# A change to a kernel

A Trainium2 kernel in raw Bass. Each change is traced through the code before it is run; then its result is given, and at the end why.

## The inputs

From the reference program:

~~~python
D_MODEL = 1024
BATCH = 1
SEQ = 512
DEPTH = 2
DEC_BATCH = 8
DEC_SEQ = 8
PAST_LEN = 2048
PAGE_SIZE = 128
HEAD_DIM = 64
N_HEADS = D_MODEL // HEAD_DIM
SCALE = HEAD_DIM ** -0.5
H_A = N_HEADS // 2
KV_A = 2
G_A = H_A // KV_A
H_IDX = 8
D_IDX = 64
DSA_TOPK = 256
H_B = N_HEADS - H_A
DILATIONS = ((128, 1), (512, 4), (2048, 16))
B_WIN = max(w for w, _ in DILATIONS)
H_C = N_HEADS
KV_C = 2
G_C = H_C // KV_C
CMP_STRIDE = 16
CMP_LEN = 2 * CMP_STRIDE
SEL_BLOCK = 64
SEL_TOPK = 16
C_WIN = 512
SEL_BONUS = 1e3
D_FF = 2816
CONV_W = 3
N_BUCKETS = 32
T5_MAX_DIST = 128
ALPHA = (2 * DEPTH) ** 0.25
BETA = (8 * DEPTH) ** -0.25
LN_EPS = 1e-5
N_AB = (DEPTH + 1) // 2
N_C = DEPTH // 2
Q_BLOCK = 128
NSA_Q_BLOCK = 32
NEG_INF = -1e30
AB_SPLITS = (H_A * HEAD_DIM, KV_A * HEAD_DIM, KV_A * HEAD_DIM, H_IDX * D_IDX, D_IDX, H_IDX,
             H_B * HEAD_DIM, H_B * HEAD_DIM, H_B * HEAD_DIM)
AB_COLS = sum(AB_SPLITS)
C_COLS = sum(C_SPLITS)
B_BUF = min(B_WIN, PAST_LEN)
~~~

The reference program's inputs, by name, type and shape:

~~~text
x_prompt: float32 [1, 512, 1024]
x_sample: float32 [8, 8, 1024]
cache_a_kv: float32 [1, 160, 128, 2, 2, 64]
cache_a_kidx: float32 [1, 160, 128, 64]
cache_c_kv: float32 [1, 160, 128, 4, 2, 64]
state_b_kv: float32 [1, 8, 2048, 2, 8, 64]
state_c_kv: float32 [1, 8, 512, 2, 2, 64]
state_ffn: float32 [2, 8, 2, 5632]
page_table: int32 [8, 16]
rel_bias: float32 [32, 16]
w_in_ab: float32 [1, 1024, 2888]
w_out_ab: float32 [1, 1024, 1024]
w_in_c: float32 [1, 1024, 1840]
w_out_c: float32 [1, 1024, 1024]
phi_pe: float32 [1, 2, 32, 64]
phi_w1: float32 [1, 2, 32, 64, 64]
phi_b1: float32 [1, 2, 64]
phi_w2: float32 [1, 2, 64, 64]
ln1_g: float32 [2, 1024]
ln1_b: float32 [2, 1024]
ln2_g: float32 [2, 1024]
ln2_b: float32 [2, 1024]
ffn_up: float32 [2, 1024, 5632]
ffn_conv_w: float32 [2, 3, 5632]
ffn_conv_b: float32 [2, 5632]
ffn_down: float32 [2, 2816, 1024]
~~~

## The kernel

This version passes the check below. Parts that the changes do not touch are left out, as marked.

~~~python
from contextlib import ExitStack, contextmanager
import concourse.bass as bass
import numpy as np
from concourse import mybir
F32 = mybir.dt.float32
BF16 = mybir.dt.bfloat16
F32R = mybir.dt.float32r
I32 = mybir.dt.int32
ALU = mybir.AluOpType
ACT = mybir.ActivationFunctionType
AX_X = mybir.AxisListType.X
P = 128
D = 1024
KC = D // P
SEQ = 512
NQ = SEQ // P
NB, NS = 8, 8
TS = NB * NS
T = SEQ + TS
TH = T // 2
TILES = [(i * P, P) for i in range(NQ)] + [(SEQ, TS)]
NT = len(TILES)
PAST = 2048
# ... lines 24 to 27 left out
NCH = PAST // STRIDE
N_HEADS = 16
# ... lines 30 to 32 left out
B_WINDOWS = ((128, 1), (512, 4), (2048, 16))
# ... lines 34 to 36 left out
N_SEL = 33
SEL_TOP = 16
SEL_BONUS = 1e3
D_FF = 2816
NF = D_FF // P
# ... lines 42 to 51 left out
TA_K, TA_V, TA_KI, TA_W, TB_K, TB_V, TAB = 0, 128, 256, 320, 328, 840, 1352
TC_G, TC = 768, 816
FAR = 2056
LV = FAR + P
LU = SEQ + 2 * P
KIND_FULL, KIND_WIN, KIND_DIL = 0, 1, 2
# ... lines 58 to 81 stand in the diff
    def __init__(self, nc, p, io, keep, dram):
        self.nc, self.io, self.keep, self.dram = nc, io, keep, dram
        self.onehot = p.sb("onehot", [32, self.W])
        self.table = p.sb("table", [32, N_HEADS])
        self.base = p.sb("base", [N_HEADS, self.W])
        self.vec = p.sb("vec", [N_HEADS, 3, self.W])
        self.rep8 = p.sb("rep8", [P, 1], I32)
        self.pages = p.sb("pages", [P, NB], I32)
        self.x_in = [p.sem(f"x_in{t}") for t in range(NT)]
        (self.ident_in, self.buckets_in, self.mask_in, self.loaded, self.turned, self.high, self.low, self.base_ready, self.base_out,
         self.vec_done, self.stored, self.iota_done, self.rem_done, self.rows_done) = (p.sem(n) for n in (
             "ident_in", "buckets_in", "mask_in", "loaded", "turned", "x_high", "x_low", "base_ready", "base_out", "vec_done",
             "tables_stored", "iota_done", "rem_done", "rows_done"))
        self.ranges = [(c, min(512, self.W - c)) for c in range(0, self.W, 512)]
    def sync_first(self, sp):
        keep, io = self.keep, self.io
# ... lines 98 to 113 left out
        keep = self.keep
# ... lines 115 to 133 left out
    def views(self, n, banks):
        t, half = divmod(n, 2)
        lo, m = TILES[t]
        part = (slice(0, P), slice(4 * half, 4 * half + 4), slice(lo, lo + m))
        return banks[n % 4][:, :].rearrange("p (k c) -> p k c", k=4)[:, :, 0:m], self.keep.xh[part], self.keep.xl[part]
    def scalar(self, act, banks):
        io, keep = self.io, self.keep
# ... lines 141 to 144 left out
        for name, held in keep.consts.items():
# ... lines 146 to 150 left out
    def vector(self, dve, tables, banks):
# ... lines 152 to 154 left out
        for n in range(self.FILLS):
            source, high, low = self.views(n, banks)
# ... lines 157 to 159 left out
        keep = self.keep
# ... lines 161 to 176 left out
def low_part(dve, low, whole, high):
    return dve.tensor_tensor(low, whole, high.bitcast(F32), ALU.subtract)
def split_product(pe, out, wh, wl, xh, xl, first, last):
    for weights, moving, start, stop in ((wh, xh, first, False), (wh, xl, False, False), (wl, xh, False, last)):
        for o, x in zip(out, moving):
            done = pe.matmul(o, weights, x, start=start, stop=stop)
# ... lines 183 to 196 stand in the diff
        high, low, stored = p.sem("w_high"), p.sem("w_low"), p.sem("stored")
        done, copied0, copied1 = p.sem("done"), p.sem("copied0"), p.sem("copied1")
        st_free = [p.sem(f"st_free{i}") for i in range(4)]
        wv = w_in.rearrange("(k p) n -> p k n", p=P)
        zero_set = p.sem("zero_set")
        setup = None if setup_of is None else Setup(nc, p, *setup_of)
        first_banks, second_banks = [pair[0] for pair in acc], [pair[1] for pair in acc]
        blocks = 4 * loops
        rest_blocks = [(2 * loops * 256, P), (2 * loops * 256 + P, P), (groups * 256, tail)]
        block = p.body.enter_context(nc.Block())
        @block.sync
# ... lines 208 to 217 stand in the diff
                sp.dma_start(w[:, s, :, 0:cw], wv[:, :, c0:c0 + cw]).then_inc(w_loaded[s], 16)
            if late_loads is not None:
                late_loads(sp)
            if setup is not None:
                setup.sync_last(sp)
                sp.wait_ge(zero_set, 1)
            for dst, src in late_stores:
                sp.dma_start(dst, src).then_inc(stored, 16)
            if late_stores:
                sp.wait_ge(stored, 16 * len(late_stores))
# ... lines 228 to 240 left out
        def _(pe):
# ... lines 242 to 246 left out
            with pe.Fori(0, loops) as i:
                for s in range(2):
                    pe.wait_ge(low, i * 2 + (s + 3))
                    for j in range(2):
                        column_block(pe, i * 4 + 2 * s + j, s, j * P, 2 * s + j)
            pe.wait_ge(low, 2 * loops + 3)
            for j in range(2):
# ... lines 254 to 261 stand in the diff
            dve.wait_ge(high, g + 1)
            low_part(dve, wl[:, s, :, :], w[:, s, :, :], wh[:, s, :, :]).then_inc(low, 1)
        @block.scalar
        def _(act):
            if setup is not None:
# ... lines 267 to 269 left out
            def evacuate(n, i, slot, row, m):
                act.wait_ge(done, n + 5)
                act.wait_ge(st_free[slot], i * 16 + 16)
                act.copy(stage[0:m, slot, 0:TH], acc[slot][0][0:m, 0:TH]).then_inc(copied0, 1)
                act.wait_ge(copied0, n + 5)
# ... lines 275 to 281 stand in the diff
                        evacuate(i * 4 + 2 * s + j, i, 2 * s + j, i * 512 + (2 * s + j) * P, P)
                    split_high(act, i * 2 + (s + 2), i + 1, s)
            for r, (c0, m) in enumerate(rest_blocks):
                evacuate(blocks + r, loops, r, c0, m)
# ... lines 286 to 288 left out
        def _(dve):
            dve.sem_inc(low, 2)
# ... lines 291 to 307 left out
def token_major_phase(nc, name, hT, pieces, tok, stores, keep):
    chunks = [(r0 + o, min(P, n - o), c0 + o) for r0, n, c0 in pieces for o in range(0, n, P)]
    with phase(nc, name) as p:
        rows = p.sb("rows", [P, len(chunks), T])
# ... lines 312 to 347 left out
class PromptSelection:
    ROUNDS = DSA_TOP_PROMPT // 8
    def __init__(self, p, pscore, bias):
        self.pscore, self.bias = pscore, bias
        self.score = p.sb("score", [P, NQ - 1, SEQ])
        self.best = p.sb("best", [P, 2, 8])
        self.loaded, self.picked, self.marked, self.biased = (p.sem(n) for n in ("score_in", "picked", "marked", "biased"))
    def load(self, sp):
        for i in range(1, NQ):
            L = (i + 1) * P
            sp.dma_start(self.score[:, i - 1, 0:L], self.pscore[:, i - 1, 0:L]).then_inc(self.loaded, 16)
# ... lines 359 to 378 left out
        loaded, dot_done, relu_done, summed, stored = (p.sem(n) for n in ("loaded", "dot_done", "relu_done", "summed", "stored"))
# ... lines 380 to 423 left out
def prompt_attention_phase(nc, name, branches, pairs, hT, vec_up, tok, keep, tok_loads=(), sel_bias=None):
# ... lines 425 to 442 left out
        logit_ready, shifted_ready, probs_ready, turned, copied, out_ready, weighed, scaled, mixed, k_scaled = (p.sem(n) for n in names)
# ... lines 444 to 602 left out
    def __init__(self, p, score):
        self.score = score
        self.best = p.sb("best", [TS, 2, 8])
        self.picked, self.marked = p.sem("picked"), p.sem("marked")
# ... lines 607 to 623 left out
        part = p.sb("part", [16, 2, NCH * 8])
# ... lines 625 to 643 left out
        halves = [(b, f) for b in range(NB) for f in range(2)]
# ... lines 645 to 763 left out
        first = (kind * N_HEADS + h0) * LV + FAR - PAST - q + lo
        sp.dma_start(dst[q:(heads - 1) * NS + q + 1:NS, :], bass.AP(tensor=vec.tensor, offset=first, ap=[[LV, heads], [1, n]])).then_inc(done, 16)
class SampleAInputs:
    def __init__(self, nc, ctx, keep):
        def sb(name, shape):
            return ctx.enter_context(nc.sbuf_tensor(f"sa_{name}", shape, F32))
        self.kv = sb("kv0", [P, STRIDE * 256])
        self.nat = sb("nat", [P, LS])
        self.q = sb("q", [HD, H_A, TS])
        self.k_new = sb("k_new", [P, TS])
        self.v_new = sb("v_new", [NS, NB, P])
        self.loaded, self.t_in = keep.sa_loaded, keep.sa_t_in
    def load(self, sp, hT, vec, new_kv):
        sp.dma_start(self.q[:, :, :], hT[A_Q:A_Q + H_A * HD, SEQ:T].rearrange("(h e) t -> e h t", e=HD)).then_inc(self.loaded, 16)
        sp.dma_start(self.k_new[:, :], hT[A_K:A_K + P, SEQ:T]).then_inc(self.loaded, 16)
        sp.dma_start(self.v_new[:, :, :], new_kv[:, :, P:2 * P].rearrange("b q c -> q b c")).then_inc(self.loaded, 16)
        for s in range(2):
            for t in range(NS):
                first = KIND_FULL * N_HEADS * LV + FAR - PAST - t
                sp.dma_start(self.nat[s * TS + t:s * TS + (H_A - 1) * NS + t + 1:NS, :],
                             bass.AP(tensor=vec.tensor, offset=first, ap=[[LV, H_A], [1, LS]])).then_inc(self.t_in, 16)
# ... lines 785 to 796 left out
        k_new, v_new, q, nat, loaded, t_in = pre.k_new, pre.v_new, pre.q, pre.nat, pre.loaded, pre.t_in
# ... lines 798 to 989 left out
def sample_b_phase(nc, hT, vec, state, new_kv, cache_a_kv, new_a_kv, score, sa_in, keep):
    R = P
    NT_K = 10
    L = NT_K * P + NS
    ROWS = 2 * NS
    with phase(nc, "sb") as p:
# ... lines 996 to 1027 left out
        def load(sp, dst, b, col, done):
            chunks = state[b].rearrange("(g r) c -> g r c", r=STRIDE)
            sp.dma_start(dst[:, b % 2, 0:8, :], chunks[:, 0:8, col:col + 512]).then_inc(done, 16)
            late = bass.AP(tensor=state.tensor, offset=(b * PAST + 96 * STRIDE + 8) * D + col,
                           ap=[[STRIDE * D, 32], [2 * D, 4], [D, 2], [1, 512]])
            sp.dma_start(dst[:, b % 2, 8:10, :], late).then_inc(done, 16)
# ... lines 1034 to 1060 left out
        def _(pe):
# ... lines 1062 to 1093 left out
            def values(b):
# ... lines 1095 to 1098 left out
                for t in range(NT_K + 1):
                    for m in range(4):
                        cols = slice(m * P, (m + 1) * P)
                        value = v[:, b % 2, t, cols] if t < NT_K else v_new[:, b % 2, cols]
# ... lines 1103 to 1185 left out
class Norm:
    def __init__(self, p, keep):
        self.keep = keep
        self.stats = p.sb("stats", [P, NT, 2, 6])
        self.mv = p.sb("mv", [P, NT, 2])
        self.rstd = p.sb("rstd", [P, NT])
        self.g = p.sb("g", [P, D])
        self.b = p.sb("b", [P, D])
        self.params_in = p.sem("params_in")
        self.stat, self.aggr, self.root, self.inv, self.gained, self.normed = (
            p.sem(n) for n in ("stat", "aggr", "root", "inv", "gained", "normed"))
        self.turned, self.high, self.low = p.sem("x_turned"), p.sem("x_high"), p.sem("x_low")
    def load(self, sp, g, b):
        for dst, src in ((self.g, g), (self.b, b)):
            sp.dma_start(dst[:, :], src[None, :].to_broadcast([P, D])).then_inc(self.params_in, 16)
# ... lines 1201 to 1226 left out
    def wait(self, e, t):
        e.wait_ge(self.normed, t + 1)
# ... lines 1229 to 1239 left out
    def high_part(self, act, t, banks):
        lo, w = TILES[t]
        for half in range(2):
            n = 2 * t + half
            act.wait_ge(self.turned, n + 1)
            act.copy(self.keep.xh[:, 4 * half:4 * half + 4, lo:lo + w],
                     banks[n % 2][:, :].rearrange("p (k c) -> p k c", k=4)[:, :, 0:w]).then_inc(self.high, 1)
    def low_part(self, dve, t, banks):
        lo, w = TILES[t]
        for half in range(2):
            n = 2 * t + half
            dve.wait_ge(self.high, n + 1)
# ... lines 1252 to 1261 stand in the diff
        ml = p.sb("ml", [P, MT], F32R)
        w_in = [p.sem(f"w_in{k}") for k in range(KC)]
        product, summed, high, low = (p.sem(n) for n in ("product", "summed", "high", "low"))
        acc = [p.ps(f"acc{i}", [P, 512]) for i in range(6)]
        tps = [p.ps(f"tps{i}", [P, 512]) for i in range(2)]
        norm = Norm(p, keep)
        block = p.body.enter_context(nc.Block())
# ... lines 1269 to 1271 left out
        def _(sp):
            for k in range(KC):
                if k >= 4:
# ... lines 1275 to 1280 stand in the diff
                for k in range(KC):
                    if group[0] == 0:
                        pe.wait_ge(low, 2 * k + 3)
                    for t in group:
                        tile = slice(k * T + t * P, k * T + (t + 1) * P)
                        for h in range(2):
# ... lines 1287 to 1289 left out
                            cols, o = slice(h * 512, (h + 1) * 512), acc[n % 6][:, :]
# ... lines 1291 to 1317 left out
        def _(dve):
# ... lines 1319 to 1326 left out
            for group in groups:
                for t in group:
                    m = TILES[t][1]
                    for h in range(2):
# ... lines 1331 to 1333 left out
                        dve.scalar_tensor_tensor(out=x, in0=x, scalar=ALPHA, in1=acc[n % 6][0:m, :], op0=ALU.mult, op1=ALU.add).then_inc(summed, 1)
# ... lines 1335 to 1341 left out
                for t in group:
                    norm.offset(dve, t)
                    if t >= 2:
# ... lines 1345 to 1350 stand in the diff
    LAST = PAST - NS - STEPS * ROWS
    BATCHES = NB // 2
    ISSUES = BATCHES * (STEPS + 1) + BATCHES
    def __init__(self, io, half, copied):
        self.src_b, self.dst_b, self.src_c, self.dst_c = io["state_b_kv"], io["o_s_b_kv"], io["state_c_kv"], io["o_s_c_win"]
        self.batches, self.copied, self.before = range(half * NB // 2, (half + 1) * NB // 2), copied, half * 16 * self.ISSUES
    def step(self, e, i):
        for b in self.batches:
            e.dma_start(self.dst_b[b, bass.ds(i * self.ROWS, self.ROWS), :],
                        self.src_b[b, bass.ds(i * self.ROWS + NS, self.ROWS), :]).then_inc(self.copied, 16)
    def rest(self, e):
        done = self.ROWS * self.STEPS
        for b in self.batches:
            e.dma_start(self.dst_b[b, done:PAST - NS, :], self.src_b[b, NS + done:PAST, :]).then_inc(self.copied, 16)
# ... lines 1365 to 1371 stand in the diff
    NR = 2 + 2 * NB
    LOOPS = NF // 2
# ... lines 1374 to 1380 stand in the diff
        hh, hl = (t[:, :, :].rearrange("p k t -> p (k t)")[:, 0:6 * PD].rearrange("p (s f t) -> p s f t", s=3, f=2) for t in (keep.xh, keep.xl))
        ext = p.sb("ext", [P, 4, EXT])
        scratch = keep.mixT[:, :, :].rearrange("p k t -> p (k t)")
# ... lines 1384 to 1390 stand in the diff
        par_slot = p.sb("par_slot", [P, 4, 4])
        prevT = p.sb("prevT", [P, 2 * NF, 2 * NB])
        tailT = p.sb("tailT", [P, 2 * NF, NR])
        acc = [p.ps(f"acc{i}", [P, 512]) for i in range(4)]
        acc2 = [p.ps(f"acc2_{i}", [P, 512]) for i in range(4)]
        w_in = [p.sem(f"w_in{i}") for i in range(2)]
        wd_in = [p.sem(f"wd_in{i}") for i in range(4)]
        (rows_in, par_turned, par_out, prefix_in, zeroed, up_done, main_out, small_out, tails_out, conv1, conv2, conv3, gelu_done,
         hid_done, wd_used, tail_turned, tail_out, product, summed, stored) = (p.sem(n) for n in (
             "rows_in", "par_turned", "par_out", "prefix_in", "zeroed", "up_done", "main_out", "small_out", "tails_out", "conv1",
             "conv2", "conv3", "gelu_done", "hid_done", "wd_used", "tail_turned", "tail_out", "product", "summed", "stored"))
        w_high, w_low, d_high, d_low = (p.sem(n) for n in ("w_high", "w_low", "d_high", "d_low"))
        tail_stored = [p.sem(f"tail_stored{i}") for i in range(2)]
        norm = Norm(p, keep)
        wv = w_up.rearrange("(k p) n -> p k n", p=P)
        last_of_half = NF // 2 - 1
        down_acc = acc + [acc2[0]]
# ... lines 1408 to 1420 stand in the diff
                if n == 0:
                    sp.wait_ge(w_low, 2 + NF)
                if n >= 4:
# ... lines 1424 to 1429 stand in the diff
                    sp.dma_start(y[0][0, t * P:(t + 1) * P, :], keep.xtok[:, t, :]).then_inc(stored, 16)
                norm.wait(sp, NT - 1)
# ... lines 1432 to 1434 left out
        def _(pool):
            pool.memset(ext[:, :, 0:2], 0.0).then_inc(zeroed, 1)
            pool.wait_ge(zeroed, 1)
            pool.sem_inc(tails_out, 8)
            pool.wait_ge(par_out, 3)
            with pool.Fori(0, LOOPS) as i:
                for e in range(4):
                    n = i * 4 + e
                    blk = i * 2 + (e % 2 + (e // 2) * NF)
# ... lines 1444 to 1447 left out
                for e in range(4):
                    n = i * 4 + e
                    blk = i * 2 + (e % 2 + (e // 2) * NF)
                    pool.wait_ge(main_out, n + 5)
                    pool.wait_ge(small_out, n * 2 + 10)
                    pool.tensor_copy(tailT[:, bass.ds(blk, 1), 0:2].rearrange("p a r -> p (a r)"), ext[:, e, SEQ:SEQ + 2]).then_inc(tails_out, 1)
                    pool.tensor_copy(tailT[:, bass.ds(blk, 1), 2:NR].rearrange("p a (b r) -> p (a b) r", r=2),
                                     ext[:, e, S0:EXT].rearrange("p (b c) -> p b c", b=NB)[:, :, NS:NS + 2]).then_inc(tails_out, 1)
        @block.tensor
        def _(pe):
# ... lines 1458 to 1491 stand in the diff
            def down(n, j, t):
                h, f2 = divmod(n, NF // 2)
                f = 2 * f2 + j
                if h and f == 0:
                    pe.wait_ge(summed, t + 1)
                tile = slice(t * P, (t + 1) * P)
                wide, part = (wdh[:, n % 4, j, :], wdl[:, n % 4, j, :]), (hh[:, n % 3, j, tile], hl[:, n % 3, j, tile])
# ... lines 1499 to 1520 left out
            if y is None:
                for t in range(NT):
                    norm.turn(pe, t, acc2[1:3])
        def down_slot_free(e, n):
            m = n - 3
            if m == last_of_half:
                e.wait_ge(product, NT)
            elif m >= 0:
# ... lines 1529 to 1536 stand in the diff
            dve.wait_ge(w_high, g + 1)
            low_part(dve, wl[:, s, :, :], w[:, s, :, :], wh[:, s, :, :]).then_inc(w_low, 1)
        @block.scalar
# ... lines 1540 to 1546 stand in the diff
                act.wait_ge(tails_out, i * 8 + 2 * (e + 1))
                act.copy(ext[:, e, 2:2 + TH], acc[e][:, 0:TH]).then_inc(main_out, 1)
            def first_tap(i, e):
                act.wait_ge(main_out, i * 4 + (e + 5))
                act.wait_ge(small_out, i * 8 + 2 * (e + 5))
                act.wait_ge(prefix_in, i * 8 + 2 * (e + 1))
                act.wait_ge(hid_done, i * 4 + 4)
# ... lines 1554 to 1557 left out
            def step(i, ahead):
                for e in (0, 1):
                    evacuate(i, e)
                if ahead:
                    split_high(act, i * 2 + 2, i + 1, 0)
                    state_copy.step(act, i)
                for e in (0, 1):
                    first_tap(i, e)
                for e in (2, 3):
# ... lines 1567 to 1587 stand in the diff
                    if m >= 2:
                        act.wait_ge(tail_stored[m % 2], 32 * (m // 2))
                    act.copy(tail_rows[:, m % 2, :], acc2[1 + m % 2][0:NR, :]).then_inc(tail_out, 1)
                    act.wait_ge(tail_out, m + 1)
                    act.dma_start(p_tail[:, m * 512:(m + 1) * 512], tail_rows[0:2, m % 2, :]).then_inc(tail_stored[m % 2], 16)
                    act.dma_start(s_tail[:, m * 512:(m + 1) * 512], tail_rows[2:NR, m % 2, :]).then_inc(tail_stored[m % 2], 16)
            for t in range(NT):
                norm.root_of(act, t)
            if y is None:
                for t in range(NT):
                    norm.high_part(act, t, acc2[1:3])
            state_copy.wait(act)
            for m in range(2):
                act.wait_ge(tail_stored[m], 32 * len(range(m, NF // 2, 2)))
        @block.vector
        def _(dve):
# ... lines 1604 to 1616 stand in the diff
                dve.tensor_copy(ext[:, e, 2 + TH:S0], acc2[e][:, 0:SEQ - TH]).then_inc(small_out, 1)
                dve.tensor_copy(ext[:, e, S0:EXT].rearrange("p (b c) -> p b c", b=NB)[:, :, 2:2 + NS],
                                acc2[e][:, SEQ - TH:TH].rearrange("p (b q) -> p b q", q=NS)).then_inc(small_out, 1)
# ... lines 1620 to 1626 left out
            def gated(i, e):
# ... lines 1628 to 1631 left out
                dve.tensor_tensor(hid[:, bass.ds(f, 1), SEQ:T].rearrange("p a (b q) -> p (a b) q", q=NS),
                                  sample_columns(gelu[:, e, :], S0), sample_columns(conv[:, 2 + e, :], S0), ALU.mult).then_inc(hid_done, 1)
            def step(i, ahead):
                for e in (0, 1):
                    evacuate(i, e)
                if ahead:
                    split_low(dve, i * 2 + 2, 0)
                for e in (0, 1):
                    later_taps(i, e)
                for e in (2, 3):
# ... lines 1642 to 1651 stand in the diff
                x = keep.xtok[0:m, t, h * 512:(h + 1) * 512]
                dve.scalar_tensor_tensor(out=x, in0=x, scalar=ALPHA, in1=down_acc[t][0:m, :], op0=ALU.mult, op1=ALU.add).then_inc(summed, 1)
            with dve.Fori(0, LOOPS - 1) as i:
# ... lines 1655 to 1661 stand in the diff
                if last_of_half + 3 < n <= last_of_half + 3 + NT:
# ... lines 1663 to 1672 stand in the diff
                norm.statistics(dve, t, 1)
# ... lines 1674 to 1676 left out
            if y is None:
# ... lines 1678 to 1681 left out
    return bass.AP(tensor=row.tensor, offset=row.offset + start, ap=[list(a[0]), [NS + 2, NB], [1, NS]])
def load_phi(nc, sp, io, w1, x, loaded):
    with nc.allow_non_contiguous_dma(reason="small transposed parameters"):
        for a in range(2):
            r = slice(a * HD, (a + 1) * HD)
            sp.dma_start(w1[r, :, :], io["phi_w1"][a].rearrange("j e f -> e j f")).then_inc(loaded, 16)
            sp.dma_start(x[r, 2 * SEQ:], io["phi_pe"][a].rearrange("j e -> e j")).then_inc(loaded, 16)
def prompt_compressed_phase(nc, hT, tok, w1, x, io, keep):
    NC = SEQ // STRIDE - 1
    CH = SEQ // STRIDE
    with phase(nc, "pcmp") as p:
# ... lines 1693 to 1695 left out
        hid = p.sb("hid", [P, 2, CH])
# ... lines 1697 to 1845 left out
def sample_c_phase(nc, hT, vec, cache_kv, state, new_kv, new_win, io, keep):
    rows_in_cache = cache_kv.rearrange("n (c j) s g e -> (n c) (j s g e)", j=STRIDE)
    R = N_HEADS * NS
    NC = NCH - 1
# ... lines 1850 to 1856 left out
        hid = p.sb("hid", [HD, 2, 2, NC])
# ... lines 1858 to 2346 left out
class Keep:
    pass
@contextmanager
def x_parts(nc, keep, name):
    with nc.sbuf_tensor(name + "_h", [P, KC, T], F32R) as keep.xh, nc.sbuf_tensor(name + "_l", [P, KC, T], F32R) as keep.xl:
# ... lines 2352 to 2357 stand in the diff
    dram.hT_c = nc.dram_tensor("hT_c", [C_COLS, T], F32, kind="Internal").ap()
    dram.vec = nc.dram_tensor("vec", [3, N_HEADS, LV], F32, kind="Internal").ap()
    with ExitStack() as ctx:
        def sb(name, shape, dt=F32):
            return ctx.enter_context(nc.sbuf_tensor(name, shape, dt))
        keep.xtok = sb("xtok", [P, NT, D])
        keep.mixT = sb("mixT", [P, KC, T])
        keep.ident = sb("ident", [P, P])
        keep.ident_bf = sb("ident_bf", [P, P], BF16)
        keep.causal = sb("causal", [P, P])
        keep.chunk_row = sb("chunk_row", [P, NB], I32)
        keep.eps = sb("eps", [P, 1])
        copied = ctx.enter_context(nc.semaphore("state_copied"))
        keep.kidx_in = [ctx.enter_context(nc.semaphore(f"kidx_in{b}")) for b in range(NB)]
        keep.a_kv_in = [ctx.enter_context(nc.semaphore(f"a_kv_in{i}")) for i in range(4)]
        keep.sa_loaded, keep.sa_t_in = (ctx.enter_context(nc.semaphore(n)) for n in ("sa_loaded", "sa_t_in"))
        keep.c_kv_in = [ctx.enter_context(nc.semaphore(f"c_kv_in{i}")) for i in range(2)]
        consts = [("same_token", [P, 16]), ("pick_row", [TS, NB, TS]), ("new_causal", [TS, NS]), ("group_sum", [P, 16]),
                  ("group_spread", [16, P]), ("sel_bonus", [16, N_SEL])]
# ... lines 2377 to 2382 stand in the diff
        keep.gate_tok = sb("gate_tok", [P, NQ, 48])
        keep.cmp_const = sb("cmp_const", [HD, 2])
        keep.consts = held
        nc.vector.memset(keep.eps[:, :], LN_EPS)
        with x_parts(nc, keep, "x0"), nc.sbuf_tensor("zero", [P, D], F32) as keep.zero:
            empty = keep.zero[:, None, :].to_broadcast([P, 12, D])
            project_phase(nc, "proj_ab", io["w_in_ab"], AB_COLS, dram.hT_ab, keep,
                          late_stores=[(io["o_p_b_kv"][0:3 * SEQ, :].rearrange("(p n) c -> p n c", p=P), empty)], setup_of=(io, keep, dram))
        with ExitStack() as ab:
            score = ab.enter_context(nc.sbuf_tensor("sample_score", [TS, LS], F32))
            with nc.sbuf_tensor("tok_ab", [P, NT, TAB], F32) as tok:
# ... lines 2394 to 2405 left out
            with ExitStack() as pr:
# ... lines 2407 to 2412 left out
                ], [(B_Q + m * P, H_A // 2 + m, [(0, 2 * m)]) for m in range(H_B // 2)] + [(A_Q + m * P, m, [(1, 2 * m)]) for m in range(H_A // 2)],
                    dram.hT_ab, dram.vec_up, v_tok, keep, tok_loads=[
                    (v_tok[:, :, 0:P], io["o_p_a_kv"].rearrange("(i p) c -> p i c", p=P)[:, :, P:2 * P]),
                    (v_tok[:, :, P:], io["o_p_b_kv"][3 * SEQ:, :].rearrange("(i p) c -> p i c", p=P)[:, :, 512:D]),
# ... lines 2417 to 2430 stand in the diff
                (io["o_p_c_win"].rearrange("(i p) c -> p i c", p=P), tok[:, 0:NQ, 512:768]),
                (io["o_s_c_kv"].rearrange("b q c -> (b q) c"), tok[0:TS, NQ, 0:512]),
            ] + [(io["o_s_c_win"][b, C_WIN - NS:C_WIN, :], tok[b * NS:(b + 1) * NS, NQ, 512:768]) for b in range(NB)], keep)
            prompt_compressed_phase(nc, dram.hT_c, tok, cmp_w1, cmp_x, io, keep)
            prompt_attention_phase(nc, "pc", [
                dict(heads=N_HEADS, k=C_KV + 2 * P, kv=2, v=3 * P, kind=KIND_FULL, h0=0, sel=False, gate=N_HEADS),
                dict(heads=N_HEADS, k=C_KV + 4 * P, kv=2, v=5 * P, kind=KIND_WIN, h0=0, sel=False, gate=2 * N_HEADS),
# ... lines 2438 to 2448 stand in the diff
    far = 16 + (np.log(nf / np.float32(16)) / np.float32(np.log(8.0)) * np.float32(16)).astype(np.int32)
    return np.where(n < 16, n, np.minimum(far, 31))
def distance_rows(dist):
    buckets, mask = np.zeros((32, len(dist)), np.float32), np.zeros((3, len(dist)), np.float32)
    buckets[t5_buckets(dist), np.arange(len(dist))] = 1.0
    held = sum(((dist >= 0) & (dist <= w) & (dist % d == 0)).astype(np.float64) for w, d in B_WINDOWS)
# ... lines 2455 to 2458 left out
def shape_constants():
# ... lines 2460 to 2471 left out
    blk = np.arange(N_SEL)
# ... lines 2473 to 2507 left out
    arrays, io = {}, {}
# ... lines 2509 to 2512 left out
        io[name] = nc.dram_tensor(name, list(a.shape), mybir.dt.from_np(a.dtype), kind="ExternalInput").ap()
    for name, view, _ in OUTS:
# ... lines 2515 to 2518 left out
~~~

## The check

Each version is built for the chip and then run in the instruction-level simulator with its race detector on. The run must end, and the outputs must be finite and agree with the reference within bounds. A version can fail by a data race, a semaphore race, a deadlock, NaN or inf, wrong values, a read of memory that it has not written, or a refusal by the build. The simulator fills memory that was never written with NaN and refuses most reads of bytes that still belong to an earlier tile. The race detector takes semaphore waits and drains, with what follows from them, as order. Queue order serves between TensorE's matmuls and transposes, except in the row-tile case below; on another engine it does not order a compute instruction's write after an earlier compute instruction's read, whatever the distance. It also counts as data races, when nothing orders them, two engines on one PSUM bank and 32-partition quadrant, reads included; two matmuls from different row tiles of one tiling mode into one bank and quadrant; and two Pool instructions in which different Q7 cores both read or both write the same 16 partitions, the cores being counted from each operand's start partition. A wait on an engine's compute instruction covers its earlier compute instructions. Most reads of SBUF or PSUM bytes last written under another tensor's name are refused, padding included.

## Change 1, to the kernel above

~~~diff
--- before.py
+++ after.py
@@ -58,24 +58,27 @@
 class Phase:
     def __init__(self, nc, ctx, name):
         self.nc, self.ctx, self.name, self.sems = nc, ctx, name, []
-        self.body = ExitStack()
+        self.body, self.retire = ExitStack(), ExitStack()
     def sb(self, name, shape, dt=F32):
         return self.ctx.enter_context(self.nc.sbuf_tensor(f"{self.name}_{name}", shape, dt))
     def ps(self, name, shape, dt=F32):
         return self.ctx.enter_context(self.nc.psum_tensor(f"{self.name}_{name}", shape, dt))
     def sem(self, name):
-        s = self.ctx.enter_context(self.nc.semaphore(f"{self.name}_{name}"))
+        s = self.retire.enter_context(self.nc.semaphore(f"{self.name}_{name}"))
         self.sems.append(s)
         return s
+RETIRED = []
 @contextmanager
 def phase(nc, name):
     with ExitStack() as ctx:
         p = Phase(nc, ctx, name)
         with p.body:
             yield p
-        for s in p.sems:
-            nc.gpsimd.sem_clear(s)
-        nc.all_engine_barrier()
+    for s in p.sems:
+        nc.gpsimd.sem_clear(s)
+    while RETIRED:
+        RETIRED.pop().close()
+    RETIRED.append(p.retire)
 class Setup:
     W = LV + LU
     FILLS = 2 * NT
@@ -183,14 +186,15 @@
     return done
 def halves(x, k):
     return x[:, k, 0:TH], x[:, k, TH:T]
-def project_phase(nc, name, w_in, cols, hT, keep, late_stores=(), late_loads=None, setup_of=None):
+def project_phase(nc, name, w_in, cols, hT, keep, late_stores=(), late_loads=None, setup_of=None, ring=None):
     groups, tail = cols // 256, cols % 256
     loops = groups // 2
     assert groups == 2 * loops + 1 and 0 < tail <= P
     with phase(nc, name) as p:
-        w = p.sb("w", [P, 2, KC, 256])
+        w = p.sb("w", [P, 2, KC, 256]) if ring is None else ring.slots
         wh = p.sb("wh", [P, 2, KC, 256], F32R)
         wl = p.sb("wl", [P, 2, KC, 256], F32R)
+        held = 0 if ring is None else 1
         stage = p.sb("stage", [P, 4, T])
         acc = [[p.ps(f"acc{i}_{h}", [P, 512]) for h in range(2)] for i in range(4)]
         w_loaded = [p.sem(f"w_loaded{i}") for i in range(2)]
@@ -208,10 +212,10 @@
         def _(sp):
             if setup is not None:
                 setup.sync_first(sp)
-            with sp.Fori(0, loops) as i:
+            with sp.Fori(0, loops - held) as i:
                 for s in range(2):
-                    sp.wait_ge(low, i * 2 + (s + 1))
-                    sp.dma_start(w[:, s, :, :], wv[:, :, bass.ds(i * 512 + s * 256, 256)]).then_inc(w_loaded[s], 16)
+                    sp.wait_ge(low, i * 2 + (s + 1 + 2 * held))
+                    sp.dma_start(w[:, s, :, :], wv[:, :, bass.ds(i * 512 + (held * 512 + s * 256), 256)]).then_inc(w_loaded[s], 16)
             for s, cw in ((0, 256), (1, tail)):
                 c0 = (2 * loops + s) * 256
                 sp.wait_ge(low, 2 * loops + s + 1)
@@ -254,8 +258,11 @@
                 column_block(pe, blocks + j, 0, j * P, j)
             pe.wait_ge(low, 2 * loops + 4)
             column_block(pe, blocks + 2, 1, 0, 2)
-        def split_high(act, g, i, s):
-            act.wait_ge(w_loaded[s], i * 16 + 16)
+        def split_high(act, g, i, s, first=False):
+            if first and ring is not None:
+                ring.wait(act, s)
+            else:
+                act.wait_ge(w_loaded[s], i * 16 + 16 * (1 - held))
             act.wait_ge(done, g * 2 + 2)
             act.copy(wh[:, s, :, :], w[:, s, :, :]).then_inc(high, 1)
         def split_low(dve, g, s):
@@ -275,7 +282,7 @@
                 act.wait_ge(copied1, n + 5)
                 act.dma_start(hT[bass.ds(row, m), :], stage[0:m, slot, :]).then_inc(st_free[slot], 16)
             for s in range(2):
-                split_high(act, s, 0, s)
+                split_high(act, s, 0, s, first=True)
             with act.Fori(0, loops) as i:
                 for s in range(2):
                     for j in range(2):
@@ -1252,10 +1259,10 @@
             low_part(dve, self.keep.xl[:, 4 * half:4 * half + 4, lo:lo + w],
                      banks[n % 2][:, :].rearrange("p (k c) -> p k c", k=4)[:, :, 0:w],
                      self.keep.xh[:, 4 * half:4 * half + 4, lo:lo + w]).then_inc(self.low, 1)
-def output_phase(nc, name, w_out, g, b, keep):
+def output_phase(nc, name, w_out, g, b, next_up, keep):
     MT = KC * T + P - TS
     with phase(nc, name) as p:
-        w = p.sb("w", [P, 4, D])
+        w = keep.ring.flat.rearrange("p (s c) -> p s c", s=4)
         wh = p.sb("wh", [P, KC, D], F32R)
         wl = p.sb("wl", [P, KC, D], F32R)
         mh = p.sb("mh", [P, MT], F32R)
@@ -1275,6 +1282,9 @@
                     sp.wait_ge(low, 2 * (k - 4) + 3)
                 sp.dma_start(w[:, k % 4, :], w_out[k * P:(k + 1) * P, :]).then_inc(w_in[k], 16)
             norm.load(sp, g, b)
+            for s in range(2):
+                sp.wait_ge(low, 2 * (2 * s + 5) + 3)
+                keep.ring.load(sp, s, next_up[:, s * D_FF:s * D_FF + 2 * P])
         @block.tensor
         def _(pe):
             for group in groups:
@@ -1345,6 +1355,16 @@
                         norm.low_part(dve, t - 2, tps)
             for t in range(NT - 2, NT):
                 norm.low_part(dve, t, tps)
+class Ring:
+    def __init__(self, nc, ctx, name, loaded):
+        self.slots = ctx.enter_context(nc.sbuf_tensor(name, [P, 2, KC, 256], F32))
+        self.flat = self.slots[:, :, :, :].rearrange("p s k c -> p (s k c)")
+        self.loaded, self.loads = loaded, [0, 0]
+    def load(self, sp, s, columns):
+        sp.dma_start(self.slots[:, s, :, :], columns.rearrange("(k p) n -> p k n", p=P)).then_inc(self.loaded[s], 16)
+        self.loads[s] += 16
+    def wait(self, e, s):
+        e.wait_ge(self.loaded[s], self.loads[s])
 class StateCopy:
     ROWS = 192
     STEPS = 10
@@ -1365,7 +1385,7 @@
             e.dma_start(self.dst_c[b, 0:C_WIN - NS, :], self.src_c[b, NS:C_WIN, :]).then_inc(self.copied, 16)
     def wait(self, e):
         e.wait_ge(self.copied, self.before + 16 * self.ISSUES)
-def ffn_phase(nc, name, w_up, conv_w, conv_b, w_down, prev, g, b, p_tail, s_tail, y, state_copy, keep):
+def ffn_phase(nc, name, w_up, conv_w, conv_b, w_down, prev, g, b, p_tail, s_tail, y, state_copy, next_in, keep):
     EXT = 2 + SEQ + NB * (2 + NS)
     CV = EXT - 2
     S0 = 2 + SEQ
@@ -1374,7 +1394,7 @@
     PD = SEQ + P
     LATE = 3
     with phase(nc, name) as p:
-        w = p.sb("w", [P, 2, KC, 256])
+        w = keep.ring.slots
         wh = p.sb("wh", [P, 2, KC, 256], F32R)
         wl = p.sb("wl", [P, 2, KC, 256], F32R)
         wd, wdh, wdl = (t[:, :, :, :].rearrange("p s k c -> p (s k c)").rearrange("p (n f c) -> p n f c", n=4, f=2) for t in (w, wh, wl))
@@ -1384,7 +1404,7 @@
         conv = scratch[:, 0:4 * CV].rearrange("p (e c) -> p e c", e=4)
         gelu = scratch[:, 4 * CV:6 * CV].rearrange("p (e c) -> p e c", e=2)
         hid = p.sb("hid", [P, NF, T])
-        rows = hid[0:2 * NB, :, :].rearrange("r n t -> r (n t)")[:, 0:2 * D_FF]
+        prev_rows = hid[0:2 * NF, :, :].rearrange("n f t -> n (f t)")[:, 0:2 * NB * P].rearrange("n (r p) -> n r p", p=P)
         tail_rows = p.sb("tail_rows", [NR, 2, 512])
         par_rows = p.sb("par_rows", [2 * NF, 4, P])
         par = p.sb("par", [P, 4, 2 * NF])
@@ -1408,13 +1428,13 @@
         block = p.body.enter_context(nc.Block())
         @block.sync
         def _(sp):
-            sp.dma_start(rows, prev.rearrange("b r c -> (b r) c")).then_inc(rows_in, 16)
+            sp.dma_start(prev_rows, prev.rearrange("b r (n p) -> n (b r) p", p=P)).then_inc(rows_in, 16)
             sp.dma_start(par_rows[:, 0:3, :], conv_w.rearrange("j (n p) -> n j p", p=P)).then_inc(rows_in, 16)
             sp.dma_start(par_rows[:, 3, :], conv_b.rearrange("(n p) -> n p", p=P)).then_inc(rows_in, 16)
-            with sp.Fori(0, LOOPS) as i:
+            with sp.Fori(0, LOOPS - 1) as i:
                 for s in range(2):
-                    sp.wait_ge(w_low, i * 2 + (s + 1))
-                    sp.dma_start(w[:, s, :, :], wv[:, :, bass.ds(i * 2 * P + s * D_FF, 2 * P)]).then_inc(w_in[s], 16)
+                    sp.wait_ge(w_low, i * 2 + (s + 3))
+                    sp.dma_start(w[:, s, :, :], wv[:, :, bass.ds(i * 2 * P + (2 * P + s * D_FF), 2 * P)]).then_inc(w_in[s], 16)
             norm.load(sp, g, b)
             for n in range(NF):
                 h, f = divmod(n, NF // 2)
@@ -1424,6 +1444,10 @@
                     sp.wait_ge(d_low, 2 * (n - 4) + 2)
                 src = w_down[2 * f * P:(2 * f + 2) * P, h * 512:(h + 1) * 512].rearrange("(f p) c -> p f c", p=P)
                 sp.dma_start(wd[:, n % 4, :, :], src).then_inc(wd_in[n % 4], 16)
+            if next_in is not None:
+                for s in (1, 0):
+                    sp.wait_ge(d_low, 2 * (NF - 1 - 2 * s) + 2)
+                    keep.ring.load(sp, s, next_in[:, s * 256:(s + 1) * 256])
             if y is not None:
                 for t in range(NQ):
                     norm.wait(sp, t)
@@ -1458,34 +1482,42 @@
             pe.sem_inc(up_done, 4)
             pe.sem_inc(main_out, 4)
             pe.sem_inc(small_out, 8)
+            def up_block(i, s, part):
+                e = 2 * s + part
+                if part == 0:
+                    pe.wait_ge(w_low, i * 2 + (s + 3))
+                pe.wait_ge(main_out, i * 4 + (e + 1))
+                pe.wait_ge(small_out, i * 8 + 2 * (e + 1))
+                out, cols = (acc[e][:, 0:TH], acc2[e][:, 0:TH]), slice(part * P, (part + 1) * P)
+                for k in range(KC):
+                    last = split_product(pe, out, wh[:, s, k, cols], wl[:, s, k, cols], halves(keep.xh, k), halves(keep.xl, k),
+                                         k == 0, k == KC - 1)
+                last.then_inc(up_done, 1)
+            up_block(0, 0, 0)
             pe.wait_ge(rows_in, 48)
             for j in range(4):
-                last = pe.transpose(acc2[0][:, j * 2 * NF:(j + 1) * 2 * NF], par_rows[:, j, :], keep.ident[0:2 * NF, 0:2 * NF])
+                last = pe.transpose(acc[3][:, j * 2 * NF:(j + 1) * 2 * NF], par_rows[:, j, :], keep.ident[0:2 * NF, 0:2 * NF])
             last.then_inc(par_turned, 1)
-            for h in range(2):
-                for n in range(NF):
-                    blk = h * NF + n
-                    last = pe.transpose(acc2[1 + h][:, n * 16:(n + 1) * 16], rows[0:16, blk * P:(blk + 1) * P], keep.ident[0:16, 0:16])
-                last.then_inc(par_turned, 1)
+            for r in range(2 * NB):
+                last = pe.transpose(acc2[2 + r // 8][:, (r % 8) * 2 * NF:(r % 8 + 1) * 2 * NF], prev_rows[:, r, :],
+                                    keep.ident[0:2 * NF, 0:2 * NF])
+                if r % 8 == 7:
+                    last.then_inc(par_turned, 1)
+            up_block(0, 0, 1)
             pe.wait_ge(par_out, 3)
-            with pe.Fori(0, LOOPS) as i:
+            up_block(0, 1, 0)
+            up_block(0, 1, 1)
+            with pe.Fori(0, LOOPS - 1) as i:
                 for s in range(2):
-                    pe.wait_ge(w_low, i * 2 + (s + 3))
                     for part in range(2):
-                        e = 2 * s + part
-                        pe.wait_ge(main_out, i * 4 + (e + 1))
-                        pe.wait_ge(small_out, i * 8 + 2 * (e + 1))
-                        out, cols = (acc[e][:, 0:TH], acc2[e][:, 0:TH]), slice(part * P, (part + 1) * P)
-                        for k in range(KC):
-                            last = split_product(pe, out, wh[:, s, k, cols], wl[:, s, k, cols], halves(keep.xh, k), halves(keep.xl, k),
-                                                 k == 0, k == KC - 1)
-                        last.then_inc(up_done, 1)
+                        up_block(i + 1, s, part)
             pe.wait_ge(main_out, 4 + 2 * NF)
             pe.wait_ge(small_out, 8 + 4 * NF)
-            pe.wait_ge(tails_out, 8 + 4 * NF)
             def turn_tail(n):
                 if n >= 2:
                     pe.wait_ge(tail_out, n - 1)
+                if n == 0:
+                    pe.wait_ge(tails_out, 8 + 4 * NF)
                 for i in range(4):
                     last = pe.transpose(acc2[1 + n % 2][0:NR, i * P:(i + 1) * P], tailT[:, 4 * n + i, :], keep.ident[:, :])
                 last.then_inc(tail_turned, 1)
@@ -1529,8 +1561,11 @@
                 e.wait_ge(wd_used, m + 1 - (m > last_of_half))
             else:
                 e.wait_ge(up_done, 4 + 2 * NF)
-        def split_high(act, g, i, s):
-            act.wait_ge(w_in[s], i * 16 + 16)
+        def split_high(act, g, i, s, first=False):
+            if first:
+                keep.ring.wait(act, s)
+            else:
+                act.wait_ge(w_in[s], i * 16)
             act.wait_ge(up_done, g * 2 + 2)
             act.copy(wh[:, s, :, :], w[:, s, :, :]).then_inc(w_high, 1)
         def split_low(dve, g, s):
@@ -1540,7 +1575,7 @@
         def _(act):
             act.wait_ge(up_done, 4)
             for s in range(2):
-                split_high(act, s, 0, s)
+                split_high(act, s, 0, s, first=True)
             def evacuate(i, e):
                 act.wait_ge(up_done, i * 4 + (e + 5))
                 act.wait_ge(conv3, i * 4 + (e + 1))
@@ -1567,21 +1602,26 @@
                     evacuate(i, e)
                 if ahead:
                     split_high(act, i * 2 + 3, i + 1, 1)
+                else:
+                    down_high(0)
                 for e in (0, 1):
                     gate(i, e)
                 for e in (2, 3):
                     first_tap(i, e)
+            def down_high(n):
+                f2 = n % (NF // 2)
+                down_slot_free(act, n)
+                act.wait_ge(hid_done, 4 + 4 * (f2 + 1))
+                act.copy(hh[:, n % 3, :, 0:T], hid[:, 2 * f2:2 * f2 + 2, :]).then_inc(d_high, 1)
+                act.wait_ge(wd_in[n % 4], 16 * (n // 4 + 1))
+                act.copy(wdh[:, n % 4, :, :], wd[:, n % 4, :, :]).then_inc(d_high, 1)
             with act.Fori(0, LOOPS - 1) as i:
                 step(i, True)
             step(LOOPS - 1, False)
             state_copy.rest(act)
-            act.wait_ge(hid_done, 4 + 2 * NF)
             for n in range(NF):
-                f2 = n % (NF // 2)
-                down_slot_free(act, n)
-                act.copy(hh[:, n % 3, :, 0:T], hid[:, 2 * f2:2 * f2 + 2, :]).then_inc(d_high, 1)
-                act.wait_ge(wd_in[n % 4], 16 * (n // 4 + 1))
-                act.copy(wdh[:, n % 4, :, :], wd[:, n % 4, :, :]).then_inc(d_high, 1)
+                if n:
+                    down_high(n)
                 if 3 <= n < NF // 2 + 3:
                     m = n - 3
                     act.wait_ge(tail_turned, m + 1)
@@ -1604,13 +1644,13 @@
             dve.sem_inc(w_low, 2)
             dve.sem_inc(conv3, 4)
             dve.sem_inc(hid_done, 4)
+            for s in range(2):
+                split_low(dve, s, s)
             dve.wait_ge(par_turned, 1)
-            dve.tensor_copy(par[:, :, :], acc2[0][:, 0:8 * NF].rearrange("p (j n) -> p j n", j=4)).then_inc(par_out, 1)
+            dve.tensor_copy(par[:, :, :], acc[3][:, 0:8 * NF].rearrange("p (j n) -> p j n", j=4)).then_inc(par_out, 1)
             for h in range(2):
                 dve.wait_ge(par_turned, 2 + h)
-                dve.tensor_copy(prevT[:, h * NF:(h + 1) * NF, :], acc2[1 + h][:, 0:16 * NF].rearrange("p (n r) -> p n r", r=16)).then_inc(par_out, 1)
-            for s in range(2):
-                split_low(dve, s, s)
+                dve.tensor_copy(prevT[:, :, 8 * h:8 * h + 8], acc2[2 + h][:, 0:16 * NF].rearrange("p (r n) -> p n r", r=8)).then_inc(par_out, 1)
             def evacuate(i, e):
                 dve.wait_ge(up_done, i * 4 + (e + 5))
                 dve.wait_ge(tails_out, i * 8 + 2 * (e + 1))
@@ -1642,10 +1682,18 @@
                     evacuate(i, e)
                 if ahead:
                     split_low(dve, i * 2 + 3, 1)
+                else:
+                    down_low(0)
                 for e in (2, 3):
                     later_taps(i, e)
                 for e in (0, 1):
                     gated(i, e)
+            def down_low(n):
+                f2 = n % (NF // 2)
+                dve.wait_ge(d_high, 2 * n + 1)
+                low_part(dve, hl[:, n % 3, :, 0:T], hid[:, 2 * f2:2 * f2 + 2, :], hh[:, n % 3, :, 0:T]).then_inc(d_low, 1)
+                dve.wait_ge(d_high, 2 * n + 2)
+                low_part(dve, wdl[:, n % 4, :, :], wd[:, n % 4, :, :], wdh[:, n % 4, :, :]).then_inc(d_low, 1)
             def take_in(h, t):
                 m = TILES[t][1]
                 dve.wait_ge(product, h * NT + t + 1)
@@ -1655,7 +1703,6 @@
                 step(i, True)
             step(LOOPS - 1, False)
             for n in range(NF):
-                f2 = n % (NF // 2)
                 if n == last_of_half + 3:
                     for t in range(NT):
                         take_in(0, t)
@@ -1663,10 +1710,8 @@
                     t = n - last_of_half - 4
                     dve.wait_ge(summed, t + 1)
                     norm.statistics(dve, t, 0)
-                dve.wait_ge(d_high, 2 * n + 1)
-                low_part(dve, hl[:, n % 3, :, 0:T], hid[:, 2 * f2:2 * f2 + 2, :], hh[:, n % 3, :, 0:T]).then_inc(d_low, 1)
-                dve.wait_ge(d_high, 2 * n + 2)
-                low_part(dve, wdl[:, n % 4, :, :], wd[:, n % 4, :, :], wdh[:, n % 4, :, :]).then_inc(d_low, 1)
+                if n:
+                    down_low(n)
             for t in range(NT):
                 take_in(1, t)
                 dve.wait_ge(summed, NT + t + 1)
@@ -2352,6 +2397,7 @@
         yield
 def build(nc, io):
     keep, dram = Keep(), Keep()
+    RETIRED.clear()
     dram.vec_up = nc.dram_tensor("vec_up", [3, N_HEADS, LU], F32, kind="Internal").ap()
     dram.pscore = nc.dram_tensor("pscore", [P, NQ - 1, SEQ], F32, kind="Internal").ap()
     dram.hT_ab = nc.dram_tensor("hT_ab", [AB_COLS, T], F32, kind="Internal").ap()
@@ -2377,6 +2423,7 @@
         held = {name: sb(name, shape) for name, shape in consts}
         keep.same_token, keep.pick_row, keep.new_causal = held["same_token"], held["pick_row"], held["new_causal"]
         keep.group_sum, keep.group_spread, keep.sel_bonus = held["group_sum"], held["group_spread"], held["sel_bonus"]
+        keep.ring_in = [[ctx.enter_context(nc.semaphore(f"ring_in{i}_{s}")) for s in range(2)] for i in range(2)]
         keep.pending = ctx.enter_context(nc.semaphore("pending"))
         keep.pending_count = 0
         keep.phi_in = ctx.enter_context(nc.semaphore("phi_in"))
@@ -2417,14 +2464,15 @@
                 ], sel_bias=sel_bias)
         with ExitStack() as x1:
             x1.enter_context(x_parts(nc, keep, "x1"))
-            output_phase(nc, "out_ab", io["w_out_ab"], io["ln1_g"][0], io["ln1_b"][0], keep)
+            keep.ring = Ring(nc, x1, "ring0", keep.ring_in[0])
+            output_phase(nc, "out_ab", io["w_out_ab"], io["ln1_g"][0], io["ln1_b"][0], io["ffn_up"][0], keep)
             ffn_phase(nc, "ffn0", io["ffn_up"][0], io["ffn_conv_w"][0], io["ffn_conv_b"][0], io["ffn_down"][0], io["state_ffn"][0],
-                      io["ln2_g"][0], io["ln2_b"][0], io["o_p_ffn"][0], io["o_s_ffn"][0], None, StateCopy(io, 0, copied), keep)
+                      io["ln2_g"][0], io["ln2_b"][0], io["o_p_ffn"][0], io["o_s_ffn"][0], None, StateCopy(io, 0, copied), io["w_in_c"], keep)
             c = x1.enter_context(ExitStack())
             cmp_w1 = c.enter_context(nc.sbuf_tensor("cmp_w1", [P, 2 * STRIDE, HD], F32))
             cmp_x = c.enter_context(nc.sbuf_tensor("cmp_x", [P, 2 * SEQ + 2 * STRIDE], F32))
             project_phase(nc, "proj_c", io["w_in_c"], C_COLS, dram.hT_c, keep,
-                          late_loads=lambda sp: load_phi(nc, sp, io, cmp_w1, cmp_x, keep.phi_in))
+                          late_loads=lambda sp: load_phi(nc, sp, io, cmp_w1, cmp_x, keep.phi_in), ring=keep.ring)
             tok = c.enter_context(nc.sbuf_tensor("tok_c", [P, NT, TC], F32))
             token_major_phase(nc, "tok_c", dram.hT_c, [(C_KV, 768, 0), (C_G, 48, TC_G)], tok, [
                 (io["o_p_c_kv"].rearrange("(i p) c -> p i c", p=P), tok[:, 0:NQ, 0:512]),
@@ -2438,11 +2486,14 @@
             ], [(C_Q + m * P, m, [(0, 2 * m), (1, 2 * m)]) for m in range(N_HEADS // 2)], dram.hT_c, dram.vec_up, tok, keep)
         sample_c_phase(nc, dram.hT_c, dram.vec, io["cache_c_kv"], io["state_c_kv"], io["o_s_c_kv"],
                        io["o_s_c_win"][:, C_WIN - NS:C_WIN, :], io, keep)
-        with x_parts(nc, keep, "x2"):
-            output_phase(nc, "out_c", io["w_out_c"], io["ln1_g"][1], io["ln1_b"][1], keep)
+        with x_parts(nc, keep, "x2"), ExitStack() as x2:
+            keep.ring = Ring(nc, x2, "ring1", keep.ring_in[1])
+            output_phase(nc, "out_c", io["w_out_c"], io["ln1_g"][1], io["ln1_b"][1], io["ffn_up"][1], keep)
             ffn_phase(nc, "ffn1", io["ffn_up"][1], io["ffn_conv_w"][1], io["ffn_conv_b"][1], io["ffn_down"][1], io["state_ffn"][1],
                       io["ln2_g"][1], io["ln2_b"][1], io["o_p_ffn"][1], io["o_s_ffn"][1], (io["o_y_prompt"], io["o_y_sample"]),
-                      StateCopy(io, 1, copied), keep)
+                      StateCopy(io, 1, copied), None, keep)
+    while RETIRED:
+        RETIRED.pop().close()
 def t5_buckets(dist):
     n = np.maximum(dist, 0)
     nf = np.maximum(n, 1).astype(np.float32)
~~~

### Trace

1. Hunks in order.
- Phase: semaphores move to a `retire` stack; the clears stay and `nc.all_engine_barrier()` goes; the previous phase's semaphores are freed at the end of the next phase.
- project_phase: optional `ring` replaces `w`; `held` shifts loop count, columns and waits.
- split_high there: the first trip calls `ring.wait`.
- output_phase: `w` is a view of the ring; two ring loads of the next up weights are added.
- Ring class: `slots`, `loaded`, and the Python list `loads`.
- ffn_phase: `w` is the ring; `prev_rows` replaces `rows`; the SP loop starts at group 1; two loads of `next_in` at the end.
- ffn tensor: `up_block` is split out, transposes move to `acc[3]`, `acc2[2]`, `acc2[3]`, and the `tails_out` wait moves.
- ffn scalar and vector: `first=True`, `down_high(0)` and `down_low(0)` pulled into the last step, `split_low` moved up.
- build: `keep.ring_in` semaphores, two rings, the new arguments, the final drain of RETIRED.

2. Does dropping the barrier leave a clear unordered with a wait? Phase n's semaphores stay allocated through phase n+1 and are freed only at its end, so n+1 takes other ones. The clears stand on gpsimd before its part of n+1. Ordering the clears before n+2 rests on the join at the end of n+1's `nc.Block()`. The earlier version also placed its clears straight after that block, so it needed the same join. The printed lines show no conflict.

3. project_phase with the ring: C_COLS is 1024+768+48 = 1840, so groups = 7, tail = 48, loops = 3. SP makes 2 trips. Trip 0, s=0 waits `low` >= 3 and loads columns 512..767. `low` starts at 2, and the split of group 0 makes it 3, so slot 0 is free. Trip 1, s=1 waits 6 and loads from 1280. The remaining loads wait 7 and 8 and start at 1536 and 1792. On act the trip for i+1 waits `i * 16 + 0`: 16, 32, 48; each slot gets 2 + 1 loads = 48. With held = 0 the old counts return. These counts agree.

4. Ring loads in output_phase: `flat` is 2*8*256 = 4096 elements, four slots of 1024. Ring slot 0 covers old slots 0 and 1, last held by k = 4 and 5. The reuse rule for k' is `low` >= 2k'+3, so k'=5 gives 13, and the new wait 2*(0+5)+3 is 13. For s=1, k'=7 gives 17, and 2*(2+5)+3 is 17. The columns `s * D_FF` to `+ 2 * P` match up group 0 of each half. Closed by `sp.wait_ge(low, 2 * (2 * s + 5) + 3)`.

5. Ring loads at the end of ffn0: NF = 22. The `wd` slots are n%4, each 1024 elements; ring slot 1 covers 2 and 3 (last n = 18, 19), slot 0 covers 0 and 1 (last n = 20, 21). The waits are d_low >= 2*19+2 = 40 for s=1 and 2*21+2 = 44 for s=0. Each n gives d_low two increments, so the split that reads `wd` is over. The memory is safe.

6. Which value does `ring.wait` use? `load` does `self.loads[s] += 16` in Python while the kernel is built, and `wait` emits `e.wait_ge(self.loaded[s], self.loads[s])` with the value at that moment. After out_ab, loads = [16, 16], and `ring_in0_s` will reach 16 once the up weights land. In ffn0 the `@block.sync` body comes first in the code; with `next_in = io["w_in_c"]` it calls `keep.ring.load(sp, s, ...)` for s = 1 and 0, which makes loads = [32, 32]. The `@block.scalar` body follows and its first lines call `split_high(act, s, 0, s, first=True)`, which calls `keep.ring.wait(act, s)`. If the bodies are run in the order of the code, the emitted wait is ring_in0 >= 32, not 16.

7. Could that wait be met? The second 16 on slot 0 comes from the ffn0 load behind d_low >= 44, and on slot 1 from the one behind d_low >= 40. d_low comes from `down_low`, which waits `d_high`; d_high comes from `down_high` on act, after the first split_high on the same queue. Even earlier, SP waits w_low >= 3 for its first loop load; w_low starts at 2 and the third count is `split_low(dve, 0, 0)`, which waits w_high >= 1 from the blocked copy. PE's `up_block(0, 0, 0)` waits w_low >= 3 too. So act waits on SP, SP on dve, and dve on act. Semaphore waits are held by the issuing sequencer, as the Trainium skill says of DMAs (page "DMA: Bandwidth & Descriptors"), so SP does not pass its wait. The cycle does not depend on timing.

8. Would a deferred or different building order spare it? Only building scalar before sync within one Block would give 16. The printed code writes sync first, and the helper functions are defined between the bodies just before use, which fits building in text order. The printed lines show no other order. In ffn1 `next_in` is None, so loads stays [16, 16] and the wait is right; in proj_c the wait of 32 is also right. Only ffn0 suffers.

9. Remaining places: ffn PSUM. `up_block(0,0,0)` writes acc[0], acc2[0]; transposes write acc[3] (4*44 = 176 columns) and acc2[2], acc2[3] (8*44 = 352 columns). `up_block(0,0,1)` writes acc[1], acc2[1]; `pe.wait_ge(par_out, 3)` precedes the writes to e = 2 and 3. The DVE reads thus do not meet a PE write of those banks. `prev_rows` is 44 partitions by 16*128 = 2048 columns, under the 22*576 of hid. The copy into `prevT[:, :, 8h:8h+8]` keeps r = b*2+row. Closed.

10. The early down step: `down_high(0)` needs up_done >= 48, reached once the last up block is done, and hid_done >= 8, from early trips. The `wd` load for n=0 needs w_low >= 24, all 22 splits. `down_low(0)` on dve stands after `evacuate(2, 3)` and waits d_high 1 and 2, which act gives before its gates. No new cycle. The act waits in the loop are `i * 16` with i from 1 to 10, and SP loads 10 times per slot: 160 = 160. Closed.

11. Weighing: slot reuse, column offsets, banks and loop counts hold. The one fault is the build-time count in `ring.wait`, met at the first ScalarE split of ffn0, where a wait for 32 stands before work that the second load needs. Built in the order of the code, every schedule stops there, before any value can be wrong. The forecast is a deadlock in ffn0; the doubt left is the order in which the Block builds its bodies.

Verdict before the run: it deadlocks (chance of passing: 17 in 100).

### Result

The version deadlocked.

~~~text
DeadlockException: Deadlock detected!
simulate(): machine quiescent with 10 timeline(s) still parked — deadlock:
  Core 0: DVE waits for ACT, ACT waits for SP, SP waits for DVE.
  The program has branches, so an instruction said to be still to come may never run.
  Core 0: DVE is stuck at I-8360 (TensorTensor, kernel.py:181): ffn0_w_high (Sem155) is 0 and must be >= 1. ACT I-7948 (TensorCopy, kernel.py:1570) would add 1, but comes 1 instruction after I-7947, where ACT is stuck; 3 more instructions would add to it.
  Core 0: ACT is stuck at I-7947 (EventSemaphore, just before kernel.py:1570): ring_in0_0 (Sem117) is 16 and must be >= 32. SP I-6508 (DMACopy, kernel.py:1364) would add 16, but comes 32 instructions after I-18777, where SP is stuck.
  Core 0: SP is stuck at I-18777 (FusedRegOps, just before kernel.py:1437): ffn0_w_low (Sem184) is 2 and must be >= 3. DVE I-8360 (TensorTensor, kernel.py:181) would add 1, but DVE is stuck at it; 3 more instructions would add to it.
  Core 0: PL is stuck at I-6516 (RegisterMove, just after kernel.py:1460): ffn0_par_out (Sem128) is 0 and must be >= 3. DVE I-8364 (TensorCopy, kernel.py:1650) would add 1, but comes 2 instructions a
~~~

## Trying a fix

Step 6 found it: ACT at `ring_in0_0` >= 32 is the build-time count after `next_in`; SP's `ffn0_w_low` >= 3 and DVE's `ffn0_w_high` >= 1 close step 7's cycle. `ffn_phase` must fix the counts before its sync body; the printed `project_phase` wait already follows all its loads.

~~~diff
--- before.py
+++ after.py
@@ -1396,4 +1396,5 @@
     with phase(nc, name) as p:
         w = keep.ring.slots
+        ring_due = list(keep.ring.loads)
         wh = p.sb("wh", [P, 2, KC, 256], F32R)
         wl = p.sb("wl", [P, 2, KC, 256], F32R)
@@ -1564,5 +1565,5 @@
         def split_high(act, g, i, s, first=False):
             if first:
-                keep.ring.wait(act, s)
+                act.wait_ge(keep.ring.loaded[s], ring_due[s])
             else:
                 act.wait_ge(w_in[s], i * 16)
~~~

The copied list stays at [16, 16] in both ffn phases, while `proj_c` still waits for 32. The ffn0 increments to 32 stand behind `d_low`, hence after the ScalarE waits, so they do not race. No space or semaphore is added. What remains is a second fault past ffn0's start: the moved transposes, `down_high(0)`, the reused ring or the dropped barrier. Their counts and banks agree on recount, so a pass is likely. Chance of passing: 85 in 100.

The patched version passed the check.

The pass confirms that a count fixed before the sync body frees ffn0, and shows no second fault behind the deadlock; the patched version was not run on a chip. The patch cures the fault and gives up neither the prefetch nor any overlap, and adds no order. `Ring.wait` still reads the live count: `project_phase` is right only because it calls no ring load, so the same copy there would guard it.

## Why change 1 failed

The deciding rule is in the code: `Ring.wait` turns the Python count into a constant when the wait is built, so it asks for every load built so far, later ones of the same phase included. Before the change, the first split waited for `i * 16 + 16` with i = 0, a value that no other load could raise. The same semaphore values would be demanded on a chip, so it would hang as well (not run).

The trace in hindsight. Step 6 decided it by evaluating `self.loads[s]` at build time, and step 7 closed the three-engine cycle. The result settles the doubt in step 8: the sync body is built before the scalar one.

Step 2 rested on the block's closing join, which is not printed; the patched version still leaves the barrier out and passes.

To carry over. When a wait value is read from a Python counter that loads advance during building, list the order in which the engine bodies are built and check that no load which is issued only after that wait has already raised the counter.
